# A change to a kernel

A Trainium2 kernel in raw Bass. Each change is traced through the code before it is run; then its result is given, and at the end why.

## The inputs

From the reference program:

~~~python
D_MODEL = 1024
BATCH = 1
SEQ = 256
DEPTH = 2
N_MIXERS = 2
N_SSM_LAYERS = (DEPTH + 1) // 2
N_ATTN_LAYERS = DEPTH // 2
SSM_WIDTH = D_MODEL
SSM_GROUP = 16
SSM_GROUPS = SSM_WIDTH // SSM_GROUP
SSM_STATE = 64
DT_MIN = 1e-3
DT_MAX = 1e-1
HEAD_DIM = 128
N_HEADS = D_MODEL // HEAD_DIM
ATTN_WIDTH = N_HEADS * HEAD_DIM
ROT_DIM = HEAD_DIM // 4
ROPE_THETA = 500000.0
MOBA_BLOCK = 256
MOBA_TOPK = 3
Q_CHUNK = 128
NORM_EPS = 1e-6
MLA_HEADS = 8
MLA_NOPE = 64
MLA_ROPE = 32
MLA_V = 64
MLA_Q_RANK = 256
MLA_KV_RANK = 128
Q_BLOCK = 128
CONV_CH = 512
CONV_WIDTH = 31
RET_HEADS = 4
RET_DK = 128
RET_DV = 256
RET_CHUNK = 128
FFN_HIDDEN = -(-8 * D_MODEL // (3 * 256)) * 256
N_BRANCH = 3
ROPE_BASE = 10000.0
EPS = 1e-6
IN_SPLITS = (MLA_Q_RANK, MLA_KV_RANK, MLA_ROPE, 2 * CONV_CH,
             RET_HEADS * RET_DK, RET_HEADS * RET_DK, RET_HEADS * RET_DV, RET_HEADS * RET_DV,
             N_BRANCH * D_MODEL)
_drawn_inputs = setup_inputs
def setup_inputs(seed=0):
    out = dict(first_inputs(seed))
    for name, value in second_inputs(seed + 1).items():
        if name != "x":
            out[name + "_2"] = value
    return out
def setup_inputs(seed=0):
    import zlib
    import numpy as np
    out = dict(_drawn_inputs(seed))
    spreads = {}
    factors = {'norm_g': 3.538,
     'ssm_a_re': 43.493,
     'ssm_b_glu': 8.0,
     'attn_q_gain': 8.0,
     'attn_k_gain': 8.0,
     'ln_ffn_post_2': 16.783,
     'mla_q_norm_2': 21.819,
     'mla_kv_norm_2': 8.0,
     'conv_ln_g_2': 22.512,
     'conv_ln_b_2': 23.856,
     'ret_gn_g_2': 27.552,
     'ln_mix_post_2': 8.0,
     'ln_ffn_pre_2': 3.658,
     'conv_b_dw_2': 8.0,
     'ret_decay_logits_2': 29.72}
    for name, (base, spread) in spreads.items():
        noise = np.random.default_rng([zlib.crc32(name.encode()), seed]).standard_normal(out[name].shape)
        drawn = base * np.exp(spread * noise) if base else spread * noise
        out[name] = __import__('jax').numpy.asarray(drawn.astype(out[name].dtype))
    for name, factor in factors.items():
        out[name] = (out[name] * factor).astype(out[name].dtype)
    return out
~~~

## The kernel

This version passes the check below. Parts that the changes do not touch are left out, as marked.

~~~python
import math
from contextlib import ExitStack
import numpy as np
import concourse.bass as bass
from concourse import mybir
F32 = mybir.dt.float32
F32R = mybir.dt.float32r
I32 = mybir.dt.int32
ALU = mybir.AluOpType
ACT = mybir.ActivationFunctionType
AX = mybir.AxisListType.X
P = 128
SEQ = 256
TT = SEQ // P
D = 1024
DT = D // P
EPS = 1e-6
GROUPS, GROUP, STATE = 64, 16, 64
SUB = 8
NSUB = SEQ // SUB
Q = GROUPS // 2
PARTS = 4
PQ = Q // PARTS
PCOLS = D // PARTS
JB = P // NSUB
GB = GROUPS // PARTS // JB
HEADS, HD = 8, 128
ROT = HD // 4
DEPTH2 = 2
MLA_H, NOPE, ROPE, MV = 8, 64, 32, 64
MQK = NOPE + ROPE
QR, KVR = 256, 128
CONV, TAPS = 512, 31
PAD = TAPS // 2
RH, RDK, RDV = 4, 128, 256
HID = 2816
HT = HID // P
FCH = 256
FFN_F = HT // 2 - 1
R, R0 = 6, 4
# ... lines 41 to 46 stand in the diff
ATTN_AHEAD = 18
MLA_END = 60
def weight_plan():
    chunks = []
    def add(name, n, width, ktiles):
        slots = [(k, min(2, ktiles - k)) for k in range(0, ktiles, 2)]
        for i in range(n):
            chunks.append((f"{name}{i}", width, slots))
    add("ssm_in.", 4, 512, DT)
    add("glu.", 2, 512, DT)
    add("ssm_out.", 2, 512, DT)
    for i in ATTN_ORDER:
        chunks.append((f"attn_in.{i}", 512, [(k, 2) for k in range(0, DT, 2)]))
    add("attn_out.", 2, 512, DT)
    for l in range(DEPTH2):
        add(f"L{l}.lat.", 1, QR + KVR + ROPE, DT)
        add(f"L{l}.glu.", 2, 512, DT)
        add(f"L{l}.uq.", 2, 384, QR // P)
        add(f"L{l}.ukv.", 2, 512, KVR // P)
        add(f"L{l}.ret.", 6, 512, DT)
        add(f"L{l}.gate.", 6, 512, DT)
        add(f"L{l}.mla_o.", 2, 512, 4)
        add(f"L{l}.ret_o.", 2, 512, DT)
        add(f"L{l}.conv_o.", 2, 512, 4)
        add(f"L{l}.out.", 2, 512, DT)
        add(f"L{l}.ffn.", HID // FCH, 2 * FCH, DT)
        add(f"L{l}.down.", 2, 512, HT)
    slot, off, table, slots = 0, 0, {}, []
    for c, (name, width, parts) in enumerate(chunks):
        table[name] = dict(index=c, width=width, first=slot, n=len(parts))
        for k, nk in parts:
            slots.append(dict(chunk=name, k=k, nk=nk, width=width, off=off))
            off += P * nk * width
            slot += 1
    return table, slots, off
def rope_tables_host(dim, theta, n):
    half = dim // 2
    inv = (np.float32(theta) ** (-(np.arange(half, dtype=np.float32) * np.float32(2.0)) / np.float32(dim))).astype(np.float32)
    ang = np.arange(n, dtype=np.float32)[:, None] * inv[None, :]
    return np.cos(ang.astype(np.float64)).astype(np.float32), np.sin(ang.astype(np.float64)).astype(np.float32)
C_ID, C_MASK = 0, 128
CAUSAL = P + SEQ
C_COS1 = C_MASK + CAUSAL
C_SIN1 = C_COS1 + TT * ROT // 2
C_DF = C_SIN1 + TT * ROT // 2
C_DB = C_DF + TT * SEQ
C_INVR = C_DB + TT * SEQ
C_INVM = C_INVR + RDK // 2
N_CONST = C_INVM + ROPE // 2
N_ANG = GROUPS // 2 + RDK + ROPE
NORMS = ["hn", "h1"] + [f"L{l}.{n}" for l in range(DEPTH2) for n in ("h", "h2")]
def shape_constants():
    c = np.zeros((P, N_CONST), np.float32)
    c[:, C_ID:C_ID + P] = np.eye(P, dtype=np.float32)
    q = np.arange(SEQ).reshape(TT, P).T
    k = np.arange(SEQ)
    mask = np.where(k[None, None, :] <= q[:, :, None], 0.0, -1e30)
    c[:, C_MASK:C_MASK + P] = mask[:, 0, 0:P]
    c[:, C_MASK + P:C_COS1] = mask[:, 1, :]
    cos, sin = rope_tables_host(ROT, 500000.0, SEQ)
    c[:, C_COS1:C_SIN1] = cos.reshape(TT, P, -1).transpose(1, 0, 2).reshape(P, -1)
    c[:, C_SIN1:C_DF] = sin.reshape(TT, P, -1).transpose(1, 0, 2).reshape(P, -1)
    c[:, C_DF:C_DB] = np.maximum(k[None, None, :] - q[:, :, None], 0).reshape(P, -1)
    c[:, C_DB:C_INVR] = np.maximum(q[:, :, None] - k[None, None, :], 0).reshape(P, -1)
    base = np.float32(10000.0)
    c[:, C_INVR:C_INVM] = (base ** (-np.arange(0, RDK, 2, dtype=np.float32) / np.float32(RDK)))[None]
    c[:, C_INVM:N_CONST] = (base ** (-np.arange(0, ROPE, 2, dtype=np.float32) / np.float32(ROPE)))[None]
    return c
TWO_PI = 2.0 * math.pi
PI_A = 6.28125
PI_B = float(np.float32(round((TWO_PI - PI_A) * 2.0 ** 21) / 2.0 ** 21))
PI_C = TWO_PI - PI_A - PI_B
ROUND = 12582912.0
PI_IN = 3.1415925
class Count:
    def __init__(self):
        self.n = 0
    def __call__(self):
        self.n += 1
        return 1
def build(nc, stream, consts, x_in, ssm_ab, ssm_ldt, ssm_bc, rows, qk_gain, positions, decay, conv_p, lat_gain, out):
    table, slots, _ = weight_plan()
    NS = len(slots)
    a, b = table["glu.0"]["first"], table["glu.1"]["first"]
    slots[a:a + DT] = [slots[n] for n in (a, a + 1, b, b + 1, a + 2, b + 2, a + 3, b + 3)]
    a, b = table["attn_out.0"]["first"], table["attn_out.1"]["first"]
    slots[a:a + DT] = [slots[n + k] for k in range(DT // 2) for n in (a, b)]
    for name, c in table.items():
        at = [n for n, x in enumerate(slots) if x["chunk"] == name]
        c["start"], c["end"] = at[0], at[-1] + 1
        c["par"] = 0 if WHOLE // 2 <= c["first"] < WHOLE else c["index"] % 2
    tiled = ["glu.0", "glu.1", "ssm_out.1", "attn_out.0", "attn_out.1"] + [f"L{l}.{n}.1" for l in range(DEPTH2) for n in ("conv_o", "out", "down")]
    tiled = {name: n + 1 for n, name in enumerate(tiled)}
    u_scr = nc.dram_tensor("u_scratch", [PARTS * JB, SEQ, GB * GROUP], F32, kind="Internal").ap()
    y_scr = nc.dram_tensor("y_scratch", [PARTS * JB, SEQ, GB * GROUP], F32, kind="Internal").ap()
    ctx = ExitStack()
    with ctx:
        def sb(name, shape, dt=F32, scope=None):
            return (scope or ctx).enter_context(nc.sbuf_tensor(name, shape, dt))
        def sem(name):
# ... lines 147 to 163 stand in the diff
        for n in range(NS):
            more = any(a + R <= n < b for a, b in zip(begins, ends))
            p = n % R0 if n < WHOLE else min(range(R + R_MORE * more), key=lambda p: last_in.get(p, -1))
            place.append(p)
            if n >= WHOLE:
                last_in[p] = n
        loads = [place[:n + 1].count(place[n]) for n in range(NS)]
        before = [max((m for m in range(n) if place[m] == place[n]), default=None) for n in range(NS)]
        for a in begins:
            for p in range(R, R + R_MORE):
# ... lines 174 to 184 stand in the diff
        hT = sb("h_T", [P, TT, D])
        gains = sb("gains", [P, 2, D])
        junk = sb("junk", [P, D])
        stat = sb("stat", [P, 256])
        minus_half = sb("minus_half", [P, 16])
        lg = sb("log_gamma", [P, 16])
        lgw = sb("log_gamma_work", [P, 6, 16])
        ret_rot = sb("ret_cos_sin", [P, 2, TT, RDK // 2])
# ... lines 193 to 199 stand in the diff
        f_lo = sb("act_F_lo", [P, DT, SEQ], F32R)
        with ExitStack() as s1:
            uT = sb("u_T", [P, TT, D], F32, s1)
            zT = sb("z_T", [P, TT, D], F32, s1)
            ab = sb("ssm_ab", [P, 2, Q], F32, s1)
            pdt = sb("ssm_dt", [P, Q], F32, s1)
            par = sb("ssm_par", [P, 20, Q], F32, s1)
            pw = sb("powers", [P, 2, SUB + 1, Q], F32, s1)
            pwb = sb("powers_reversed", [P, 2, SUB, Q], F32, s1)
            bc = sb("ssm_bc", [P, 4, GROUP, Q], F32, s1)
            turn = sb("turns", [P, 2, Q, NSUB], F32, s1)
            rho = sb("decays", [P, Q, NSUB], F32, s1)
            b_mat = sb("b_mats", [P, 2, PQ, SUB * GROUP], F32, s1)
            c_mat = sb("c_mats", [P, 4, PQ, SUB * GROUP], F32, s1)
            minus_pi = sb("minus_powers", [P, SUB, Q], F32, s1)
            col_rows = sb("column_rows", [2 * DT, P], F32, s1)
            cols_F = sb("columns", [P, 2 * DT], F32, s1)
            d_pat = sb("d_pattern", [P, DT, GROUP], F32, s1)
            one_of = sb("one_of_group", [P, GROUP], F32, s1)
            gel = sb("gelu_parts", [P, 2, 2 * P], F32, s1)
            b_mat_T = sb("b_mats_T", [P, 2, PQ, P], F32, s1)
            c_pair = sb("c_pairs", [P, 2, PQ, 2, GROUP], F32, s1)
            taps_sb = sb("taps", [P, 2 * P], F32, s1)
            taps_T = sb("taps_T", [P, PQ, 2, GROUP], F32, s1)
            u_sub = sb("u_sub", [P, 2, SUB, GB * GROUP], F32, s1)
            u_by_group = sb("u_by_group", [P, GB, SUB, GROUP], F32, s1)
            u_group_F = sb("u_groups", [P, 2, GB, P], F32, s1)
            scan_w = sb("scan_work", [P, 4, PQ, NSUB], F32, s1)
            st = sb("states", [P, 2, 2, PQ, NSUB], F32, s1)
            y_sub = sb("y_sub", [P, SUB, GB * GROUP], F32, s1)
            gelu_w = sb("scan_more", [P, TT, PCOLS], F32, s1)
            ang_w = scan_w[:, 3, :, :].rearrange("p q k -> p (q k)")
            ev = sb("turn_step", [P, 4, Q], F32, s1)
            yT = hT
        with ExitStack() as s2:
            qT = sb("q_T", [P, TT, D], F32, s2)
            kT = sb("k_T", [P, TT, D], F32, s2)
            vT = sb("v_T", [P, TT, D], F32, s2)
            szF = sb("silu_z_F", [P, HEADS, SEQ], F32, s2)
            qkg = sb("qk_gain", [P, 2, HD], F32, s2)
            sq = sb("squares", [P, TT, 512], F32, s2)
            ropt = sb("rope_tmp", [P, TT, 4, 64], F32, s2)
            a_qk = sb("a_qk_F", [P, 2, 512], F32, s2)
            a_s = sb("a_scores", [P, 2, CAUSAL], F32, s2)
            a_p = sb("a_probs", [P, 2, TT, SEQ], F32, s2)
            a_pt = sb("a_probs_T", [P, 2, TT, TT, P], F32, s2)
            a_st = sb("a_stat", [P, 2, 8], F32, s2)
        with ExitStack() as s3:
            h2_hi = sb("ffn_F_hi", [P, HT, SEQ], F32R, s3)
            h2_lo = sb("ffn_F_lo", [P, HT, SEQ], F32R, s3)
            ffn_t = sb("ffn_tanh_F", [P, 2, 2 * SEQ], F32, s3)
            ffn_h = sb("ffn_hid_F", [P, 2, 2 * SEQ], F32, s3)
        with ExitStack() as s4:
            latp = sb("lat_gain", [P, QR + KVR], F32, s4)
            cfp = sb("conv_params", [P, 4, TAPS + 3], F32, s4)
            sb("latent_rows_offset", [P, 24], F32, s4)
            mo_hi = sb("mla_F_hi", [P, 4, SEQ], F32R, s4)
            mo_lo = sb("mla_F_lo", [P, 4, SEQ], F32R, s4)
            c_hi, c_lo = mo_hi, mo_lo
            conv_t = sb("conv_tanh", [P, TT, CONV], F32, s4)
            conv_F = sb("conv_in_F", [P, 4, SEQ + 2 * PAD], F32, s4)
            conv_sum = sb("conv_acc_F", [P, 4, SEQ], F32, s4)
            bns = sb("bn_stats", [P, 10, 8], F32, s4)
            rope_w = conv_t[:, 0, :].rearrange("p (k h d) -> p k h d", k=4, h=MLA_H)
            rqT = sb("ret_q_T", [P, TT, 512], F32, s4)
            rkT = sb("ret_k_T", [P, TT, 512], F32, s4)
            ret_g = sb("ret_g_T", [P, TT, D], F32, s4)
            gates = sb("gates_T", [P, 3, TT, D], F32, s4)
            with ExitStack() as s5:
                cT = sb("lat_T", [P, TT, QR + KVR + ROPE], F32, s5)
                cnT = sb("lat_norm_T", [P, TT, QR + KVR], F32, s5)
            r_d = sb("r_decay_T", [P, RH, TT, SEQ], F32, s4)
            with ExitStack() as s5:
                mq = sb("mla_q_T", [P, TT, MLA_H, MQK], F32, s5)
                mk = sb("mla_k_T", [P, TT, MLA_H, MQK], F32, s5)
                mv = sb("mla_v_T", [P, TT, MLA_H, MV], F32, s5)
                m_qk = sb("m_qk_F", [P, 2, 512], F32, s5)
                m_p = sb("m_probs", [P, 2, TT, SEQ], F32, s5)
                m_pt = sb("m_probs_T", [P, 2, TT, TT, P], F32, s5)
                m_st = sb("m_stat", [P, 2, 8], F32, s5)
            with ExitStack() as s6:
                r_qk = sb("r_qk_F", [P, RH, 512], F32, s6)
                r_s = sb("r_scores_T", [P, 2, TT, SEQ], F32, s6)
            with ExitStack() as s6:
                sb("conv_rows_offset", [P, 24], F32, s6)
# ... lines 285 to 295 stand in the diff
        turned_bank = [ctx.enter_context(nc.psum_tensor(f"turned{i}", [P, 512], F32)) for i in range(2)]
        mixed_bank = [ctx.enter_context(nc.psum_tensor(f"mixed{i}", [P, 512], F32)) for i in range(2)]
        consts_in, ssm_in = sem("consts_in"), sem("ssm_in")
        x_in4 = [sem(f"{'x_and_weights' if k < R_MORE else 'x'}_in{k}") for k in range(DT // 2)]
        dt_in = sem("dt_in")
        col_rows_in, cols_turned, cols_copied = sem("col_rows_in"), sem("cols_turned"), sem("cols_copied")
        d_pattern_made = sem("d_pattern_made")
        pairs_ordered = sem("pairs_ordered")
        minus_powers_made = sem("minus_powers_made")
        turn_steps = sem("turn_steps")
        terms_made = sem("terms_made")
        y_squared = sem("y_squared")
        y_hi_made, y_lo_made = sem("y_hi_made"), sem("y_lo_made")
        y_landed = [sem(f"y_landed{k}") for k in range(PARTS)]
        raw_in = [sem(f"weights_in{i}") for i in range(R)] + x_in4[0:R_MORE]
        def loaded(n):
            return raw_in[place[n]], 16
        def landed(n):
            return 16 * (loads[n] + (place[n] >= R))
        hi_made = sem("weights_hi_made")
        lo_made = sem("weights_lo_made")
        slot_used = sem("slots_used")
        first_tile = sem("first_tiles_done")
        ffn0_tanh = sem("ffn_first_tanh")
        ffn0_hid = sem("ffn_first_hid")
        turned = sem("turned_ready")
        turned_hi = sem("turned_hi_made")
        turned_lo = sem("turned_lo_made")
        mixed = sem("mixed_ready")
        dt_exp = sem("dt_exp")
        norm_sums = sem("norm_sums")
        norm_roots = sem("norm_roots")
        rows_normed = sem("rows_normed")
        ssm_rates = sem("ssm_rates")
        ssm_mag = sem("ssm_mag")
        decay_abs = sem("decay_abs")
        decay_exp = sem("decay_exp")
        angles = sem("angles")
        sines = sem("sines")
        turns_made = sem("turns_made")
        powers_made = sem("powers_made")
        memory_set = sem("memory_set")
        toeplitz_zero = sem("toeplitz_zero")
        b_mats_made = sem("b_mats_made")
        c_mats_made = sem("c_mats_made")
        c_paired = sem("c_paired")
        taps_out = sem("taps_out")
        taps_copied = sem("taps_copied")
        b_T_copied = sem("b_T_copied")
        y_ready = sem("y_ready")
        u_copied = sem("u_copied")
        z_tanh = sem("z_tanh")
        z_silu = sem("z_silu")
        u_ordered = sem("u_ordered")
        u_groups_copied = sem("u_groups_copied")
        state_terms_read = sem("state_terms_read")
        states_made = sem("states_made")
        gelu_in = sem("gelu_in")
        gelu_tanh_made = sem("gelu_tanh_made")
        gelu_made = sem("gelu_made")
        glu_biased = sem("glu_biased")
        glu_tanh = sem("glu_tanh")
        glu_rows = sem("glu_rows")
        x_updated = sem("x_updated")
        squares_made = sem("squares_made")
        squares_summed = sem("squares_summed")
        qk_roots = sem("qk_roots")
        attn_qk_roped = sem("attn_qk_roped")
        v_copied = sem("v_copied")
        attn_z_tanh = sem("attn_z_tanh")
        attn_z_silu = sem("attn_z_silu")
        attn_rows = sem("attn_rows")
        qk_copied = sem("qk_copied")
        scores_masked = sem("scores_masked")
        max_found = sem("max_found")
        probs_made = sem("probs_made")
        probs_T_copied = sem("probs_T_copied")
        sums_inverted = sem("sums_inverted")
        probs_scaled = sem("probs_scaled")
        outs_copied = sem("outs_copied")
# ... lines 376 to 424 left out
        ssm_mats_in = sem("ssm_mats_in")
# ... lines 426 to 440 left out
        def stats_of(name, n):
            if name not in stat_cols:
                stat_cols[name] = (sum(k for _, k in stat_cols.values()), n)
# ... lines 444 to 509 left out
        def _(pe):
# ... lines 511 to 513 left out
            def whole_slot(s, par, first, last, tiles=range(TT)):
                pe.wait_ge(raw_in[place[pos]], landed(pos))
# ... lines 516 to 542 left out
            def hidden_slot(s, par, hi, lo, first, last):
# ... lines 544 to 548 left out
                for kk in range(s["nk"]):
                    k = s["k"] + kk
                    for m in range(w // P):
                        cols = slice(kk * w + m * P, kk * w + (m + 1) * P)
                        wh, wl = high(pos, cols), low(pos, cols)
                        o = acc[par][m // 2][:, (m % 2) * SEQ:(m % 2 + 1) * SEQ]
                        pe.matmul(o, wh, hi[:, k, :], start=first and kk == 0 and m % 2 == 0, stop=False, skip_group_check=True)
                        pe.matmul(o, wl, hi[:, k, :], start=False, stop=False, skip_group_check=True)
                        i = pe.matmul(o, wh, lo[:, k, :], start=False, stop=last and kk == s["nk"] - 1, skip_group_check=True)
                return i
            def tile_slot(at, t):
# ... lines 560 to 562 left out
                hi, lo, k0 = f_tiles(s["chunk"])
# ... lines 564 to 569 left out
                for kk in range(s["nk"]):
                    k = k0 + s["k"] + kk
                    wh, wl = (f(at, slice(kk * w, (kk + 1) * w)) for f in (high, low))
                    xh, xl = (f[:, k, t * P:(t + 1) * P] for f in (hi, lo))
# ... lines 574 to 578 left out
            def run(n):
                nonlocal pos
                for _ in range(n):
# ... lines 582 to 587 left out
                    elif s["chunk"] in with_channels:
                        pe.wait_ge(lo_made, pos + 1 - WHOLE)
                        hi, lo, _ = f_tiles(s["chunk"])
                        i = hidden_slot(s, par, hi, lo, first, last)
# ... lines 592 to 822 left out
            def heads(tag, n_heads, dk, src_q, src_k, qk, probs, probs_t, base, masked, roped, gap, product, ahead=()):
                for i in range(n_heads + 1):
# ... lines 825 to 841 left out
                    if i < n_heads:
                        pe.wait_ge(qk_copied, done + 1)
                        b = mix(f"{tag}.s{i}", *((scores_masked, done + 1) if masked else (probs_made, 2 * done + 2)))
                        for qt in range(TT):
                            cols = (slice(0, P), slice(P, CAUSAL))[qt] if masked else slice(qt * SEQ, (qt + 1) * SEQ)
                            x = pe.matmul(b[:, cols], qk[0:dk, i % 2, qt * P:(qt + 1) * P],
                                          qk[0:dk, i % 2, SEQ:SEQ + cols.stop - cols.start], start=True, stop=True)
# ... lines 849 to 872 left out
            for l in range(DEPTH2):
# ... lines 874 to 885 left out
                def mla_product(h, _):
# ... lines 887 to 989 left out
        def _(sp):
# ... lines 991 to 1004 left out
            def y_to_rows(qd):
# ... lines 1006 to 1008 left out
                cols = slice(qd * PCOLS, (qd + 1) * PCOLS)
                for t in range(TT):
                    sp.dma_start(yT[:, t, cols].rearrange("p (j d) -> p j d", j=JB),
# ... lines 1012 to 1015 left out
            for s, d in enumerate(slots):
                n = d["nk"] * d["width"]
                if s < DT // 2:
                    cols = slice(s * 2 * P, (s + 1) * 2 * P)
                    sp.dma_start(xT[:, :, cols], x_in[:, :, cols]).then_inc(x_in4[s], 16)
# ... lines 1021 to 1042 left out
        def _(act):
            pos = 0
            def make_hi(s):
# ... lines 1046 to 1048 left out
                act.wait_ge(raw_in[place[s]], landed(s))
                if s < WHOLE + R:
# ... lines 1051 to 1093 left out
            def evac(name, tiles=range(TT)):
                l, kind, i = split_name(name)
                cols = slice(i * 512, (i + 1) * 512)
# ... lines 1097 to 1100 left out
                for t in tiles:
                    b = bank_of(act, name, t)
                    read, value = who[t][0], who[t][1]
                    if kind == "ssm_in." and i < 2:
                        act.wait_ge(norm_roots, 1)
                        act.activation(uT[:, t, cols], b, ACT.Copy, scale=stats_of("hn", 6)[:, 2 + t:3 + t]).then_inc(read, 1)
                        act.wait_ge(read, value)
                        act.dma_start(u_scr[2 * JB * i:2 * JB * (i + 1), t * P:(t + 1) * P, :].rearrange("j p d -> p j d"),
                                      uT[:, t, cols].rearrange("p (j d) -> p j d", d=GB * GROUP)).then_inc(u_stored[i], 16)
# ... lines 1110 to 1507 left out
        def _(dve):
# ... lines 1509 to 1529 left out
            def turn_lo(name, hi, lo, ktiles, scale=1.0, k0=0, begin=0, ahead=AHEAD):
                for k in range(begin, ktiles, 2):
# ... lines 1532 to 1535 left out
                    dve.scalar_tensor_tensor(out=lo[:, k0 + k:k0 + k + nk, :].rearrange("p k t -> p (k t)"),
                                             in0=turned_bank[n % 2][:, 0:nk * SEQ], scalar=scale,
                                             in1=hi[:, k0 + k:k0 + k + nk, :].rearrange("p k t -> p (k t)").bitcast(F32),
# ... lines 1539 to 1567 left out
            def evac(name, tiles=range(TT)):
                l, kind, i = split_name(name)
                cols = slice(i * 512, (i + 1) * 512)
# ... lines 1571 to 1590 left out
                for t in tiles:
# ... lines 1592 to 1596 left out
                    elif kind in ("ssm_out.", "attn_out."):
                        tt(xT[:, t, cols], b, xT[:, t, cols], ALU.add).then_inc(read, 1)
# ... lines 1599 to 1609 left out
                    elif kind == "mla_o.":
                        stt(gates[:, 0, t, cols], gates[:, 0, t, cols], 1.0, b, ALU.add).then_inc(read, 1)
                    elif kind in ("conv_o.", "ret_o."):
                        n = 1 if kind == "conv_o." else 2
                        stt(gates[:, n, t, cols], gates[:, n, t, cols], 1.0, b, ALU.add).then_inc(read, 1)
                        dve.wait_ge(read, who[t][1])
                        x = tt(gates[:, 0, t, cols], gates[:, 0, t, cols], gates[:, n, t, cols], ALU.add)
# ... lines 1617 to 1620 left out
                    elif kind in ("out.", "down."):
                        dve.wait_ge(post_sums, 8 * l + (kind == "down.") * 4 + 2 * i + t + 1)
                        g = gain_row(dve, f"L{l}.mix_post" if kind == "out." else f"L{l}.ffn_post")
                        tt(hT[:, t, cols], b, g[:, cols], ALU.mult).then_inc(read, 1)
# ... lines 1625 to 1783 left out
            def scan_states(qd):
# ... lines 1785 to 1792 left out
                s0, s1_, s2__, s3_ = (scan_w[:, c, :, :] for c in range(4))
                tt(s0, br, ec, ALU.mult).then_inc(dve_steps, count())
# ... lines 1795 to 1798 left out
                tt(s0, s0, s1_, ALU.add).then_inc(dve_steps, count())
# ... lines 1800 to 1802 left out
                for o, x in ((s1_, s0), (s3_, s2__)):
# ... lines 1804 to 1806 left out
                tt(s0, s1_, ec, ALU.mult).then_inc(dve_steps, count())
# ... lines 1808 to 1814 left out
                tt(st[:, qd % 2, 0, :, 1:], s0[:, :, 0:n], s2__[:, :, 0:n], ALU.subtract).then_inc(dve_steps, count())
# ... lines 1816 to 1874 left out
            def y_gated(part):
# ... lines 1876 to 1878 left out
                cols = slice(part * PCOLS, (part + 1) * PCOLS)
                for t in range(TT):
                    stt(yT[:, t, cols], zT[:, t, cols], a[:, 2 + t:3 + t], yT[:, t, cols]).then_inc(dve_steps, count())
# ... lines 1882 to 2258 left out
        def _(pool):
# ... lines 2260 to 2392 left out
        l, kind = (int(name[1]), name.split(".", 1)[1]) if name[0] == "L" else (0, name)
# ... lines 2394 to 2462 left out
~~~

## The check

Each version is built for the chip and then run in the instruction-level simulator with its race detector on. The run must end, and the outputs must be finite and agree with the reference within bounds. A version can fail by a data race, a semaphore race, a deadlock, NaN or inf, wrong values, a read of memory that it has not written, or a refusal by the build. The simulator fills memory that was never written with NaN and refuses most reads of bytes that still belong to an earlier tile.

## Change 1, to the kernel above

~~~diff
--- before.py
+++ after.py
@@ -41,6 +41,7 @@
 R_MORE = 2
 AHEAD = R - 2
 SLOT = 1024
+LINE = 16
 WHOLE = 16
 ATTN_ORDER = (0, 2, 4, 1, 3, 5, 6, 7)
 QK_NO = {0: 0, 2: 1, 1: 2, 3: 3}
@@ -147,17 +148,20 @@
             return ctx.enter_context(nc.semaphore(name))
         with_channels = [name for name in table if ".ffn." in name or name in ("attn_in.6", "attn_in.7")
                          or (name[0] == "L" and ".glu." in name)]
-        sb("weights_offset", [P, 16])
+        def places(names, kind, dt, scope=None):
+            return [sb(f"weights_{kind}_{c}", [P, SLOT + LINE], dt, scope) for c in names[:-1]] + [
+                sb(f"weights_{kind}_{names[-1]}", [P, SLOT], dt, scope)]
         with ExitStack() as s0:
             sb("weights_near", [P, R0, SLOT], F32, s0)
             bcq = sb("ssm_by_pair", [P, 4, Q, GROUP], F32, s0)
         with ExitStack() as s0:
-            raw = sb("weights_raw", [P, R, SLOT], F32, s0)
-        w_lo = sb("weights_lo", [P, R, SLOT], F32R)
+            raw = places("abcdef", "raw", F32, s0)
+        w_lo = places("abcdef", "lo", F32R)
+        sb("weights_offset", [P, 8])
         with ExitStack() as s0:
             c_alt = sb("c_mats_alt", [P, 4, PQ, SUB * GROUP], F32, s0)
             f0 = sb("hn_F", [P, DT, SEQ], F32, s0)
-        w_hi = sb("weights_hi", [P, R, SLOT], F32R)
+        w_hi = places("abcdef", "hi", F32R)
         begins = [table["attn_in.0"]["start"]] + [table[f"L{l}.lat.0"]["start"] + MLA_END for l in range(DEPTH2)]
         ends = [table[f"L{l}.uq.0"]["start"] for l in range(DEPTH2)] + [NS]
         place, last_in = [], {}
@@ -174,11 +178,11 @@
                 n = min(n for n in range(a + R, NS) if place[n] == p)
                 before[n] = max(a, before[n] or 0)
         def high(n, cols):
-            return w_hi[:, place[n], cols] if place[n] < R else hi_more[:, place[n] - R, cols]
+            return w_hi[place[n]][:, cols] if place[n] < R else hi_more[place[n] - R][:, cols]
         def whole(n, cols):
-            return raw[:, place[n], cols] if place[n] < R else raw_more[:, place[n] - R, cols]
+            return raw[place[n]][:, cols] if place[n] < R else raw_more[place[n] - R][:, cols]
         def low(n, cols):
-            return w_lo[:, place[n], cols] if place[n] < R else lo_more[:, place[n] - R, cols]
+            return w_lo[place[n]][:, cols] if place[n] < R else lo_more[place[n] - R][:, cols]
         const = sb("consts", [P, N_CONST])
         ident = const[:, C_ID:C_ID + P]
         xT = sb("x_T", [P, TT, D])
@@ -193,7 +197,6 @@
         mla_rot = sb("mla_cos_sin", [P, 2, TT, ROPE // 2])
         posf = sb("positions_f", [P, TT])
         posi = sb("positions_i", [P, TT], I32)
-        sb("rows_offset", [P, 16])
         with ExitStack() as s0:
             toep = sb("toeplitz", [P, 2, SUB, PCOLS], F32, s0)
         f_hi = sb("act_F_hi", [P, DT, SEQ], F32R)
@@ -285,11 +288,12 @@
                 cf_hi = sb("conv_F_hi", [P, 4, SEQ], F32R, s6)
                 cf_lo = sb("conv_F_lo", [P, 4, SEQ], F32R, s6)
             with ExitStack() as s6:
-                sb("mla_heads", [P, 3880], F32, s6)
-                hi_more = sb("weights_hi_more", [P, R_MORE, SLOT], F32R, s6)
+                sb("mla_heads", [P, 3912], F32, s6)
+                hi_more = places("gh", "hi", F32R, s6)
+                sb("low_offset", [P, 24], F32, s6)
                 with ExitStack() as s7:
-                    raw_more = sb("weights_raw_more", [P, R_MORE, SLOT], F32, s7)
-                lo_more = sb("weights_lo_more", [P, R_MORE, SLOT], F32R, s6)
+                    raw_more = places("gh", "raw", F32, s7)
+                lo_more = places("gh", "lo", F32R, s6)
         rv = hT
         gF = hT[:, :, :].rearrange("p t d -> p (t d)").rearrange("p (h q) -> p h q", q=SEQ)
         acc = [[ctx.enter_context(nc.psum_tensor(f"acc{p}{t}", [P, 512], F32)) for t in range(TT)] for p in range(2)]
~~~

### Trace

1. Hunks in order.
   - `LINE = 16` is added (64 B).
   - The 64 B `weights_offset` at the front goes. `places()` makes one tensor per place, each padded by `LINE` except the last. `raw`, `w_lo` and `w_hi` become lists, and a 32 B `weights_offset` now sits between `w_lo` and `w_hi`. `weights_near`, `bcq`, `c_alt` and `f0` keep their shapes.
   - `high`, `whole` and `low` index the lists.
   - `rows_offset` (64 B) goes.
   - `mla_heads` grows by 128 B, `hi_more`, `raw_more` and `lo_more` become lists of two, and a 96 B `low_offset` is added.
   - No semaphore, wait, PSUM tensor or engine instruction is altered.

2. Is the indexing right? `place[n] < R` selects `raw[place[n]][:, cols]` from six entries, names `abcdef`; otherwise `raw_more[place[n] - R]` from two, names `gh`. Each tensor is `[P, 1040]` or `[P, 1024]`, and a slot uses at most 2*512 = 1024 columns. All indices are in range. Direct users of these names in left-out lines cannot be judged.

3. Does it still fit? Scopes that close give their bytes to the next tensor, so the largest sum is the permanent tensors plus s1.
   - Weights: `w_lo` 5*4160+4096 = 24896, offset 32, `w_hi` 24896, total 49824.
   - consts 1680*4 = 6720 gives 56544; xT, hT and gains (3*8192) give 81120; junk 85216; stat 86240; minus_half and lg 86368; lgw 86752; ret_rot 87776; mla_rot 88032; posf and posi 88048 (88096 if each is padded to 32 B); f_hi and f_lo 104432 (104480).
   - s1: uT and zT 16384, ab 16640, pdt 16768, par 19328, pw 21632, pwb 23680, bc 31872, turn 40064, rho 44160, b_mat 52352, c_mat 68736, minus_pi 69760, col_rows 70272, cols 70336, d_pat 70848, one_of 70912, gel 72960, b_mat_T 81152, c_pair 83200, taps 84224, taps_T 85248, u_sub 89344, u_by_group 91392, u_group 95488, scan_w 99584, st 103680, y_sub 105728, gelu_w 107776, ev 108288.
   - Total 212720 to 212768. The Trainium skill's SBUF page gives 224 KiB less 16 KiB of scratch, 212992. It fits, with little to spare.

4. Does the late group `g`, `h` reach new neighbours? Permanent s4 tensors through `r_d` end at 72608 from the scope's start.
   - Before: `hi_more` at 88128 to 96320, `raw_more`/`lo_more` at 96320 to 104512.
   - After: hi g 88256 to 92416, hi h 92416 to 96512, raw/lo g 96608 to 100768, raw/lo h 100768 to 104864.
   - In the MLA scope, mv ends at 88992, m_qk at 93088, m_p at 97184, m_pt at 101280, m_st at 101344. Before and after, hi g meets mv and m_qk, hi h meets m_qk and m_p, low g meets m_p and m_pt, low h meets m_pt and m_st.
   - In s1, hi g meets u_sub, u_by_group and u_group; hi h u_group and scan_w; low g scan_w and st; low h st and y_sub. These are also the former sets. The retention tensors end at 84896, below 88256.
   No tensor joins a set, so the waits that guarded those sets cover the same tensors.

5. `raw` and `w_lo` start at the same address, with the same name count and paddings. Place p of one therefore lies exactly on place p of the other, as do `raw_more` and `lo_more` after `low_offset`. That pairing is kept.

6. What else lies on the `raw` bytes? The first scope is `weights_near` `[P, R0, SLOT]`, 4*4096 = 16384 B, then `bcq` `[P, 4, Q, GROUP]`, 4*32*16*4 = 8192 B. From the region's start, `bcq` is 16384 to 24576.
   - Before: six places of 4096 B put place 3 at 12288 to 16384 and places 4 and 5 at 16384 to 24576. `bcq` lay exactly on places 4 and 5.
   - After: a 0, b 4160, c 8320, d 12480, e 16640, f 20800. Place 3 (d) carries data in 12480 to 16576.
   So d's last 192 B, columns 976 to 1023, now lie on `bcq`'s first 48 floats: `bcq[:, 0, 0:3, :]`. `weights_near` was not given the four 64 B lines.

7. Do the early slots use those columns? `p = n % R0 if n < WHOLE`: n = 0, 1, 2, 3 take places 0 to 3; n = 3, 7, 11 and 15 take place 3; n = 16 is the first to choose among six. The first 16 slots are four `ssm_in.` chunks of four slots, each nk 2 and width 512, so n = 1024 columns, all of d. Each such load writes the shared 192 B on all 128 partitions.

8. Could `bcq` be dead, or not yet filled, at those times? The rule `n % R0` keeps slots 0 to 15 off places 4 and 5, where `bcq` used to lie; that matches `bcq` being held while those slots pass. Its name `ssm_by_pair`, the target `bc` and `pairs_ordered` fit an input reordered early. The code that fills and reads it is left out.
   The load at n = 3 is the first occupant of place 3: `before[3]` is None, so no earlier slot's use gates it. The diff adds no wait on `pairs_ordered` or on anything else for place 3. Slot 3's DMA and the DMA that fills `bcq` are thus two writes to one range, and the reorder's reads stand against slot 3's write too. Queue order would not help: the Trainium skill's DMA page states that two DMAs on one queue are not ordered and that only a completion semaphore orders them.

9. Same test for `w_hi`: `c_alt` covers 0 to 16384 of that region and `f0` 16384 to 24576. Place d of `w_hi`, 12480 to 16576, gains 192 B of `f0`. `f0` is `hn_F`, apparently for the whole fp32 `ssm_in` slots, while hi parts begin at n = 16. The make_hi waits are partly left out, so this is lesser and stays open.

10. Weighing: space, indexing and the late group hold. The overlap of place d with `bcq` is plain arithmetic and is met at the kernel's start, with the slot 3 load against the fill and reads of `bcq`. Whatever the values would become, the race detector should meet the unordered accesses first. Forecast: a data race on the SBUF bytes shared by `weights_raw_d` and `ssm_by_pair`; the remaining doubt is the left-out fill of `bcq`.

Verdict before the run: it fails with a data race (chance of passing: 8 in 100).

### Result

The version failed with a data race.

~~~text
RaceCondition: Single-core race (core 0)
WRITE(ssm_by_pair) without proper synchronization with prior op WRITE(weights_raw_d) that updates weights_in3 to 16, but this WRITE only waited on weights_in3 >= 0. The prior op is SDMA packets on HWDGE queue of SP (qSPDynamicHW) engines 0,1,2,3,4,5,6,7,8,9,10,11,12,13,14,15 (#9 on engine 0).
Prior Instruction I-8049 :  SP DMACopy out=[dt.float32@weights_raw_d_set:[[1040, 128], [1, 1024]]] in=[dt.float32@stream_dram_set+393216:[[1024, 128], [1, 1024]]] queue=qSPDynamicHW mode=Copy oob_is_err=True cce_op=AluOpType.bypass single_packet=False ant_dge_precooked=True  update:S[weights_in3]+=16
Current Instruction I-8908 : ACT Activation wait:S[ssm_mats_in]>=16 out=[dt.float32@ssm_by_pair_set:[[2048, 128], [1, 512]]] in=[dt.float32@ssm_bc_set:[[2048, 128], [1, 32], [32, 16]], 0, 1, 0] func=ActivationFunctionType.Copy 
~~~

## Trying a fix

Steps 6 to 8 found it: weights_raw_d, filled by I-8049 (weights_in3), meets ssm_by_pair, though its writer I-8908 is an ACT copy, not a DMA. The spacer weights_near needs the four lines; step 9's c_alt and f0 need the same 256 B between them.

~~~diff
--- before.py
+++ after.py
@@ -153,5 +153,5 @@
                 sb(f"weights_{kind}_{names[-1]}", [P, SLOT], dt, scope)]
         with ExitStack() as s0:
-            sb("weights_near", [P, R0, SLOT], F32, s0)
+            sb("weights_near", [P, R0, SLOT + LINE], F32, s0)
             bcq = sb("ssm_by_pair", [P, 4, Q, GROUP], F32, s0)
         with ExitStack() as s0:
@@ -161,4 +161,5 @@
         with ExitStack() as s0:
             c_alt = sb("c_mats_alt", [P, 4, PQ, SUB * GROUP], F32, s0)
+            sb("hn_offset", [P, R0 * LINE], F32, s0)
             f0 = sb("hn_F", [P, DT, SEQ], F32, s0)
         w_hi = places("abcdef", "hi", F32R)
~~~

Both `bcq` and `f0` now cover 16640 to 24832 of their regions: past d's data, which ends at 16576, and within e and f as before. Each region ends at 24896, so the space total does not grow. One doubt remains: planes 2 and 3 of `c_alt` now also touch the last 64 B of hi b and 128 B of hi c. A wait for each plane in the left-out lines would miss that, but a wait for the whole tensor is likelier. Chance of passing: 88 in 100.

The patched version passed the check.

The run confirms the pad before `bcq` as a cure; nothing of the change or its space is given up. The pad before `f0` removes a real overlap, but "need" is unproven: the waits between `f0` and hi d are left out. The likelier whole-tensor wait on `c_alt` was a guess at left-out lines; the pass shows only that no race was met. The patched version was not run on a chip.

## Why change 1 failed

Accesses of two instructions to fp32 data in SBUF, at least one of them a write, need either disjoint bytes or an order between them; the rule comes from the message and the code. Before the change, four 4096 B places ended where `bcq` began, and slots below `WHOLE` use only those. On a chip harm is possible: the Trainium skill's overview calls unsynchronised concurrent access a real hazard, and the copy could overwrite weight columns 976 to 1023 before they are read (not run).

The trace in hindsight. The forecast was right. Steps 6 and 7 decided it, and their numbers hold.

Step 8 is false in "the DMA that fills `bcq`": the message shows an ACT Activation copying `ssm_bc` into `ssm_by_pair`. So `bc` is the source, not "the target `bc`", and the DMA-queue ordering does not apply. "The reorder's reads" is false too: the copy reads `ssm_bc` and writes the shared bytes. That part rested on left-out lines.

Step 9's overlap of 192 B between place d of `w_hi` and `f0` is real and is gone in the patched version. Whether it was a fault by itself stays open: the failing run stopped at another race, and the waits are left out. Step 9 does not look at the planes of `c_alt`, two of which now also reach hi b and hi c; the passing run met no race there. Steps 3 and 4 hold: the space fits and the neighbours are the same.

To carry over. When slots of a buffer gain padding, recompute the byte range of each slot against every tensor that shares the region in another scope, and check that a placeholder sized by slot count, such as `weights_near`, gained the same padding, or that the accesses to each new overlap are ordered.
